# A change to a kernel

A Trainium2 kernel in raw Bass. Each change is traced through the code before it is run; then its result is given, and at the end why.

## The inputs

From the reference program:

~~~python
D_MODEL = 1024
BATCH = 1
SEQ = 512
DEPTH = 1
GRID_W = 64
CTX_LEN = 256
RET_HEADS = 4
RET_DK = 128
RET_DV = 128
RET_CHUNK = 128
GLA_HEADS = 4
GLA_DK = 64
GLA_DV = 128
GLA_RANK = 16
GLA_TAU = 16.0
GLA_CHUNK = 64
RET_WIDTH = RET_HEADS * RET_DV
GLA_WIDTH = GLA_HEADS * GLA_DV
D_MIX = RET_WIDTH + GLA_WIDTH
D_FF = 2816
N_MOD = 9
ROPE_BASE = 10000.0
EPS = 1e-6
IN_WIDTHS = (RET_HEADS * RET_DK, RET_HEADS * RET_DK, RET_WIDTH, RET_WIDTH,
             GLA_HEADS * GLA_DK, GLA_HEADS * GLA_DK, GLA_WIDTH, GLA_WIDTH, GLA_RANK, GLA_RANK)
IN_COLS = sum(IN_WIDTHS)
IN_SPLITS = tuple(int(v) for v in np.cumsum(IN_WIDTHS)[:-1])
N_ATTN_HEADS = 8
HEAD_DIM = 64
ATTN_WIDTH = N_ATTN_HEADS * HEAD_DIM
N_RG_BLOCKS = 8
RG_WIDTH = 512
RG_BLOCK = RG_WIDTH // N_RG_BLOCKS
MIX_WIDTH = ATTN_WIDTH + RG_WIDTH
IN_COLS_2 = 3 * ATTN_WIDTH + 2 * RG_WIDTH
DILATED_PATTERNS = ((128, 1), (512, 4), (2048, 16))
BAND_BLOCK = 64
ROPE_THETA = 10000.0
CONV_WIDTH = 4
RG_C = 8.0
def setup_inputs(seed=0):
    out = dict(first_inputs(seed))
    for name, value in second_inputs(seed + 1).items():
        if name != "x":
            out[name + "_2"] = value
    return out
def setup_inputs(seed=0):
    import zlib
    import numpy as np
    out = dict(_drawn_inputs(seed))
    spreads = {}
    factors = {'norm1_w': 5.843,
     'ret_norm_w': 6.61,
     'gla_norm_w': 6.976,
     'norm3_w': 6.271,
     'rg_a_b_2': 8.0,
     'rg_x_b_2': 8.0,
     'norm_cross_g_2': 8.0,
     'norm_mem_g_2': 6.988,
     'norm_mlp_g_2': 5.491}
    for name, (base, spread) in spreads.items():
        noise = np.random.default_rng([zlib.crc32(name.encode()), seed]).standard_normal(out[name].shape)
        drawn = base * np.exp(spread * noise) if base else spread * noise
        out[name] = jnp.asarray(drawn.astype(out[name].dtype))
    for name, factor in factors.items():
        out[name] = (out[name] * factor).astype(out[name].dtype)
    return out
~~~

## The kernel

This version passes the check below. Parts that the changes do not touch are left out, as marked.

~~~python
import math
from contextlib import ExitStack
import numpy as np
import concourse.bass as bass
from concourse import mybir
P = 128
D = 1024
KC = D // P
LAT, CTX = 512, 256
TOK = LAT + CTX
HALF = TOK // 2
DFF = 2816
# ... lines 13 to 19 left out
PANEL = KC * P
# ... lines 21 to 30 left out
P_WIN = P_FFN1 + N_FFN
P_WOUT = P_WIN + 28
# ... lines 33 to 58 left out
DH = 64
P_BUFS = 8
# ... lines 61 to 66 left out
TILES = TOK // P
LT = LAT // P
HEADS = 4
# ... lines 70 to 77 left out
def build(nc, x_t, ctx_t, cond, ada_t, vecs, panels, lr_w, gate_w, decays, rope_grid, u_tab, level_masks, diag2, ident_h,
          ada_p, cond_t, mem_t, positions, rope_pp_h, window_bias, rg_w, out):
    f32, f32r, bf16, i32 = mybir.dt.float32, mybir.dt.float32r, mybir.dt.bfloat16, mybir.dt.int32
    ACT, ALU, AX = mybir.ActivationFunctionType, mybir.AluOpType, mybir.AxisListType
    ds = bass.ds
    with ExitStack() as stack:
        KB = 1024
        origin = -(-nc.sbuf_base // 64) * 64
        def at(name, cols, offset, dt=f32, rows=P):
            return nc.alloc_sbuf_tensor_at(name, [rows, cols], dt, offset=origin + offset)
        R_RAW, R_HI, R_LO, R_XL, R_XC, R_H, R_G = 0, 16 * KB, 32 * KB, 48 * KB, 64 * KB, 72 * KB, 120 * KB
        R_TMP, R_ADA, R_VEC = 168 * KB, 180 * KB, 202 * KB
# ... lines 90 to 101 left out
        ada_x = [at(f"ada_x{k}", D, R_G + (40 + 4 * k) * KB) for k in range(ADA_FIRST - ADA_PE)]
        ada_row = at("ada_row", 512, R_G + 6 * KB)
        ada_w = at("ada_w", ADA_RING * D, R_ADA)
        cond_b = at("cond_b", 2 * D, R_ADA + 12 * KB)
        cond_s = at("cond_s", 2 * KC, R_TMP + 10 * KB)
        cond_w = at("cond_w", 32 * KC, R_TMP + 10 * KB + 128)
        ada_prod = at("ada_prod", D, R_ADA + 20 * KB, bf16)
        vec = at("vec", N_VEC, R_VEC)
        mods = at("mods", 2 * NMOD * KC, R_VEC + 800)
        scales = at("scales", 5 * KC, R_VEC + 1408)
        gates = at("gates", 4 * KC, R_VEC + 1664)
        eps_zero = at("eps_zero", 2, R_VEC + 1792)
# ... lines 114 to 119 stand in the diff
        ident = at("ident", P, R_VEC + 5440)
        rq = at("rq", HEADS * LAT, R_G)
        rk = at("rk", HEADS * TOK, R_G + 8 * KB)
        rg = at("rg", HEADS * LAT, R_G + 20 * KB)
# ... lines 124 to 126 left out
        rv = at("rv", LT * 512, R_ADA)
        gv = at("gv", LT * 512, R_ADA + 8 * KB)
        gq = at("gq", 2 * LAT, R_ADA + 16 * KB)
        rv_c = at("rv_c", 2 * 512, R_XC)
# ... lines 131 to 145 left out
        o_sb = at("o_sb", LAT, R_TMP + 6 * KB)
        o_sq = at("o_sq", LAT, R_ADA + 20 * KB)
        o_pair = [o_sb, at("o_pair1", LAT, R_TMP + 10 * KB)]
        f_pair = [o_sq, at("f_pair1", LAT, R_ADA + 16 * KB)]
        s_gla = at("s_gla", 2 * TILES * LAT, R_G)
# ... lines 151 to 188 left out
        def bank(b, n=512, c0=0):
            return ps[:, b * 512 + c0:b * 512 + c0 + n]
        sems = {}
        def sem(name):
            sems[name] = stack.enter_context(nc.semaphore(name))
            return sems[name]
        raw_ready = [sem(f"raw_ready{s}") for s in range(RING)]
        hi_done, lo_done, panel_done = sem("hi_done"), sem("lo_done"), sem("panel_done")
        ada_ready = [sem(f"ada_ready{s}") for s in range(ADA_RING)]
        ada_used = sem("ada_used")
        x_loaded, vec_loaded, cond_loaded, consts = sem("x_loaded"), sem("vec_loaded"), sem("cond_loaded"), sem("consts")
        cond_ready = sem("cond_ready")
        ada_loaded = [sem(f"ada_loaded{kc}") for kc in range(KC)]
        adax_loaded = [sem(f"adax_loaded{k}") for k in range(ADA_FIRST - ADA_PE)]
        ada_rows_done, ada_copied = sem("ada_rows_done"), sem("ada_copied")
        condt_loaded, condt_ready, ada_mods = sem("condt_loaded"), sem("condt_ready"), sem("ada_mods")
        act_chain, dve_chain = sem("act_chain"), sem("dve_chain")
        mods_ready = sem("mods_ready")
        silu_done, up_evac, ghi_done, g_ready, down_evac = (sem(n) for n in ("silu_done", "up_evac", "ghi_done", "g_ready", "down_evac"))
        sq_ready, sum_done, stats_ready, root_ready, diag_ready, rstd_ready, xn_ready, hhi_done, h_ready = (
            sem(n) for n in ("sq_ready", "sum_done", "stats_ready", "root_ready", "diag_ready", "rstd_ready", "xn_ready", "hhi_done",
                             "h_ready"))
        out_done = sem("out_done")
        small_loaded = sem("small_loaded")
        mem_loaded, pos_loaded, win2_evac, cs_arg, cs_ready, rope2_done, bias_loaded, rg_loaded, cq_evac = (
            sem(n) for n in ("mem_loaded", "pos_loaded", "win2_evac", "cs_arg", "cs_ready", "rope2_done", "bias_loaded", "rg_loaded", "cq_evac"))
        a_scores, a_max, a_exp, a_prob, a_trans, a_copied, a_values = (
            sem(n) for n in ("a_scores", "a_max", "a_exp", "a_prob", "a_trans", "a_copied", "a_values"))
        rg_conv, rg_gates, rg_sig, rg_la, rg_exp, rg_v, rg_root, rg_hid = (
            sem(n) for n in ("rg_conv", "rg_gates", "rg_sig", "rg_la", "rg_exp", "rg_v", "rg_root", "rg_hid"))
        ls_exp, lsig_ready = sem("ls_exp"), sem("lsig_ready")
        lr_lo_done = sem("lr_lo_done")
        lr_split, lr_pe, lr_act, gate_act, gate_dve = (sem(n) for n in ("lr_split", "lr_pe", "lr_act", "gate_act", "gate_dve"))
# ... lines 222 to 233 stand in the diff
        def done(p):
            return p + RING + 1
        def token_cols(T):
# ... lines 237 to 253 left out
        def vcol(name, j=0, n=1):
            return vec[:, VEC_AT[name] + j:VEC_AT[name] + j + n]
# ... lines 256 to 306 left out
        def prob_row(N, n=LAT, c0=0):
            sl = N % P_BUFS
            half, sl = (prob_a, sl) if sl < P_BUFS // 2 else (prob_b, sl - P_BUFS // 2)
# ... lines 310 to 331 left out
        def scores_of(a):
            return s_gla[:, a * TILES * LAT:(a + 1) * TILES * LAT].rearrange("p (j i) -> p j i", j=TILES)
        @block.sync
        def _(sp):
# ... lines 336 to 340 left out
            sp.dma_start(ident[:, :], ident_h).then_inc(small_loaded, 16)
# ... lines 342 to 362 left out
            sp.wait_ge(out_done, 16 * KC)
        @block.gpsimd
        def _(pool):
# ... lines 366 to 371 stand in the diff
                            pool.wait_ge(qk_ready, n)
                        h = 2 ** (u - 1)
                        for d in range(2):
                            c = (d if h < P else 2 + d) * LAT
                            src = cum[:, c:c + LAT].rearrange("p (n h) -> p n h", h=2 * h)
                            ref = src[:, :, h - 1 + d:h + d].broadcast_to([P, LAT // (2 * h), 2 * h])
# ... lines 378 to 380 left out
            pool.memset(ones_k[:, :], 1.0 / D).then_inc(consts, 1)
            pool.memset(eps_t, EPS).then_inc(consts, 1)
            pool.memset(zero_t, 0.0).then_inc(consts, 1)
            pool.memset(cond_w[:, :], 0.0).then_inc(consts, 1)
            def low_part(s, p):
                pool.wait_ge(hi_done, p + 1)
                sl = slice(s * PANEL, (s + 1) * PANEL)
                pool.tensor_tensor(wlo[:, sl], raw[:, sl], whi[:, sl].bitcast(f32), ALU.subtract).then_inc(lo_done, 1)
# ... lines 389 to 393 left out
            with pool.Fori(1, P_WOUT // RING) as i:
                for s in range(RING):
                    low_part(s, i * RING + s)
            low_part(0, P_WOUT)
            low_part(1, P_WOUT + 1)
            gla_distances()
            low_part(2, P_WOUT + 2)
            low_part(3, P_WOUT + 3)
            with pool.Fori(P_WOUT // RING + 1, N_PANELS // RING) as i:
# ... lines 403 to 405 left out
        def _(act):
            chain = [0]
            def link(ins):
                chain[0] += 1
                ins.then_inc(act_chain, 1)
                act.wait_ge(act_chain, chain[0])
            def round_panel(s, turn, p_done=None):
                act.wait_ge(raw_ready[s], turn * 16)
                if p_done is not None:
                    act.wait_ge(panel_done, done(p_done))
                sl = slice(s * PANEL, (s + 1) * PANEL)
                act.activation(whi[:, sl], raw[:, sl], ACT.Copy).then_inc(hi_done, 1)
# ... lines 418 to 431 left out
            def square_both(kc):
# ... lines 433 to 439 left out
                act.activation(plain[:, 0:LAT], x, ACT.Square).then_inc(sq_ready, 1)
                act.activation(scaled[:, 0:LAT], x, ACT.Square, scale=vcol("final_norm_w", kc))
                act.activation(scaled[:, LAT:TOK], mem, ACT.Square).then_inc(sq_ready, 1)
            def norm(m):
                if m.n == 4:
                    act.wait_ge(means_ready, 1)
                    act.activation(rms[:, :], rms[:, :], ACT.Sqrt).then_inc(root_ready, 2)
                else:
                    act.wait_ge(stats_ready, m.n + 1)
                    act.activation(rms[:, 0:m.T // P], bank(4, m.T // P), ACT.Sqrt, bias=eps_t).then_inc(root_ready, 1)
# ... lines 450 to 468 left out
            def hidden_up(G):
# ... lines 470 to 472 left out
                def hidden(i, early=False):
                    for u in range(f_per):
# ... lines 475 to 485 left out
                        act.wait_ge(panel_done, done(G["p_up"] + i * RING + u * per_f))
# ... lines 487 to 513 left out
                follow(KC - 2)
                follow(KC - 1)
            def head_out(j):
                act.wait_ge(o_ready, j + 1)
# ... lines 518 to 529 stand in the diff
                act.wait_ge(panel_done, done(P_WOUT - 1))
                src = rg[:, j * LAT:(j + 1) * LAT]
                act.activation(o_hi[:, j * LAT:(j + 1) * LAT], src, ACT.Copy).then_inc(ohi_done, 1)
            def gate_step(n):
# ... lines 534 to 538 left out
                elif 2 <= n < 6:
# ... lines 540 to 543 left out
                    for b in range(2):
                        ins = act.activation(gate_y[:, b * HALF:(b + 1) * HALF], bank(1 + 4 * hp + 2 * b, HALF), ACT.Identity,
                                             bias=vcol(("gla_gate_b_f", "gla_gate_b_b")[d], hp))
                    link(ins)
                    link(act.activation(gate_e[:, :], gate_y[:, :], ACT.Abs))
                    link(act.activation(gate_e[:, :], gate_e[:, :], ACT.Exp, scale=-1.0))
                    act.activation(gate_e[:, :], gate_e[:, :], ACT.Ln, bias=1.0).then_inc(gate_act, 1)
# ... lines 551 to 553 left out
            def projected(n, b):
                kind, first, n_p = WIN[n]
                round_for(P_WIN, P_WOUT, first, n_p)
                act.wait_ge(panel_done, done(P_WIN + first + n_p - 1))
                j = first % 4
                if kind == "rq":
                    act.activation(rq[:, j * LAT:(j + 1) * LAT], bank(b), ACT.Copy, scale=P ** -0.5).then_inc(win_evac, 1)
                elif kind in ("rk", "gk"):
                    j = first - 20 if kind == "gk" else j
                    dst = (rk if kind == "rk" else gk)[:, j * TOK:(j + 1) * TOK]
                    act.activation(dst, bank(b, TOK), ACT.Copy).then_inc(win_evac, 1)
                elif kind == "gq":
                    j = first - 22
                    act.activation(gq[:, j * LAT:(j + 1) * LAT], bank(b), ACT.Copy, scale=64 ** -0.5).then_inc(win_evac, 1)
                elif kind in ("rg", "gg"):
                    dst = (rg if kind == "rg" else gg)[:, j * LAT:(j + 1) * LAT]
                    act.activation(dst, bank(b), ACT.Silu).then_inc(win_evac, 1)
                else:
                    if kind == "rv":
                        act.wait_ge(gate_dve, 4)
                    lat, ctx = (rv, rv_c) if kind == "rv" else (gv, gv_c)
                    for t in range(TILES):
                        dst = lat[:, t * 512:(t + 1) * 512] if t < LT else ctx[:, (t - LT) * 512:(t - LT + 1) * 512]
                        ins = act.activation(dst, bank(V_BANKS[kind][t]), ACT.Copy)
                    ins.then_inc(win_evac, 1)
            def input_projection():
# ... lines 580 to 583 left out
                for n in range(WIN_ALONE):
# ... lines 585 to 589 left out
                    if n == WIN_CONTEXT:
                        act.wait_ge(u_loaded, 16)
                        act.wait_ge(lsig_ready, 1)
                        act.wait_ge(panel_done, done(P_WIN + WIN[WIN_CONTEXT - 1][1]))
                        backward_decays(0)
                        forward_decays(0)
            def backward_decays(j):
                if j:
                    act.wait_ge(decay_made, j)
                act.activation(decay_b[:, 0:UW], u_sb[:, :], ACT.Exp, scale=nlsig[:, j:j + 1])
                act.activation(decay_b[:, UW:], u_sb[:, 256:], ACT.Exp, bias=nlsig_ctx[:, j:j + 1], scale=nlsig[:, j:j + 1])
            def forward_decays(j):
                if j:
                    act.wait_ge(s_evac, 6 * j)
                act.activation(decay_f[:, 0:UW], u_sb[:, :], ACT.Exp, scale=lsig[:, j:j + 1])
                act.activation(decay_f[:, UW:], u_sb[:, 256:], ACT.Exp, bias=lsig_ctx[:, j:j + 1], scale=lsig[:, j:j + 1]).then_inc(exp_ready, 1)
            def retention():
                for j in range(HEADS):
                    if j + 1 < HEADS:
                        backward_decays(j + 1)
                    head_out(j)
# ... lines 611 to 617 stand in the diff
                act.dma_start(diag2_sb[:, :], diag2).then_inc(masks_loaded, 16)
                context_factors(0)
                for j in range(HEADS):
                    head_hi(j)
            def queries_keys(hp):
                if hp:
# ... lines 624 to 629 stand in the diff
                for u in range(1, TOP + 1):
                    factors(0, u)
                    if u == 1:
                        queries_keys(0)
# ... lines 634 to 655 left out
            def factors(hp, u):
# ... lines 657 to 659 left out
                act.activation(v[:, :, 0, :], v[:, :, 0, :], ACT.Exp, scale=-1.0)
                act.activation(v[:, :, 1, :], v[:, :, 1, :], ACT.Exp).then_inc(x_ready, 1)
            def unit_copy(hp, u):
                for m in ((-1,) if u == 2 else (TOP - 1,) if u == TOP else ()) + ((TOP,) if u == TOP else ()):
                    act.wait_ge(unit_ready, n_unit(hp, m))
                    if hp:
                        act.wait_ge(o_ready, HEADS + 2)
                    else:
                        act.wait_ge(mix_ready, HEADS)
# ... lines 669 to 681 left out
            def pair_out(hp):
                for a in range(2):
                    act.wait_ge(o_ready, HEADS + 2 * hp + a + 1)
                    if hp:
                        act.wait_ge(mix_ready, HEADS + a + 1)
                    else:
                        act.wait_ge(mix_ready, HEADS)
                    act.activation(o_pair[a][:, :], bank(5 + 2 * a), ACT.Copy).then_inc(o_copied, 1)
                    act.activation(f_pair[a][:, :], bank(5 + 2 * a), ACT.Square).then_inc(osq_ready, 1)
            def pair_root(hp):
                act.wait_ge(var_ready, HEADS + hp + 1)
                act.activation(head_rms[:, :], bank(NORM_BANKS[0], 2 * LT), ACT.Sqrt, bias=eps_t, scale=float(D // P)).then_inc(oroot_ready, 1)
            def pair_hi(hp):
                for a in range(2):
                    j = HEADS + 2 * hp + a
                    act.wait_ge(o_scaled, j + 1)
                    act.activation(o_hi[:, j * LAT:(j + 1) * LAT], o_pair[a][:, :], ACT.Copy).then_inc(ohi_done, 1)
            def input_projection2():
# ... lines 700 to 702 left out
                for n, (kind, first, n_p) in enumerate(WIN2):
                    round_for(P_WIN2, P_WOUT2, first, n_p)
                    act.wait_ge(panel_done, done(P_WIN2 + first + n_p - 1))
# ... lines 706 to 728 left out
            def rg_step(c, step):
                if step == 0:
# ... lines 731 to 733 left out
                    for z in range(2):
                        sl = slice(z * LAT, (z + 1) * LAT)
# ... lines 736 to 738 left out
                elif step == 1:
                    act.wait_ge(rg_la, c + 1)
                    link(act.activation(rg_t[:, :], rg_r[:, :], ACT.Tanh))
                    act.activation(rg_r[:, :], rg_r[:, :], ACT.Exp, scale=-1.0).then_inc(rg_exp, 1)
                else:
                    act.wait_ge(rg_v, c + 1)
                    act.activation(rg_t[:, :], rg_t[:, :], ACT.Sqrt).then_inc(rg_root, 1)
            def rg_split():
                act.wait_ge(panel_done, done(P_WOUT2 - 1))
                for c in range(4):
                    act.activation(o_hi[:, (4 + c) * LAT:(5 + c) * LAT], ru[:, c * LAT:(c + 1) * LAT], ACT.Copy).then_inc(ohi_done, 1)
            def exponential(A, n):
                N = A["n0"] + n
                sl = N % P_BUFS
# ... lines 753 to 757 left out
                act.activation(row, src, ACT.Exp, bias=stat[:, sl:sl + 1], scale=float(A["dk"]) ** -0.5,
                               accum_out=stat[:, P_BUFS + sl:P_BUFS + sl + 1]).then_inc(a_exp, 1)
# ... lines 760 to 849 left out
        def _(dve):
            chain = [0]
            def link(ins):
                chain[0] += 1
                ins.then_inc(dve_chain, 1)
                dve.wait_ge(dve_chain, chain[0])
# ... lines 856 to 881 left out
            def token_factors(m):
                if m.n == 4:
# ... lines 884 to 887 left out
                    dve.tensor_scalar(rms[:, 2 * LT:LT + TILES], bank(4, 2, 2 * LT), EPS, None, ALU.add).then_inc(means_ready, 1)
                    dve.wait_ge(root_ready, 5)
                    dve.reciprocal(rms[:, :], rms[:, :]).then_inc(diag_ready, 2)
# ... lines 891 to 893 left out
                dve.reciprocal(rms[:, 0:n], rms[:, 0:n]).then_inc(diag_ready, 1)
            def norm(m):
# ... lines 896 to 898 left out
                for kc in range(KC + 1):
# ... lines 900 to 906 left out
                    if kc > 0 and not m.last:
# ... lines 908 to 911 left out
                        for j, (_, n, c0, _) in enumerate(m.segs()):
                            sl = slice(m.at(k, c0), m.at(k, c0) + n)
# ... lines 914 to 921 left out
                if m.n == 4:
                    dve.wait_ge(rstd_ready, 5)
                    for kc in range(KC):
                        x = x_lat[:, kc * LAT:(kc + 1) * LAT]
                        dve.scalar_tensor_tensor(x, x, vcol("final_norm_w", kc), bank(5), ALU.mult, ALU.mult).then_inc(xn_ready, 1)
            def hidden_up(G):
# ... lines 928 to 930 left out
                with dve.Fori(0, G["g"] // f_per) as i:
                    for u in range(f_per):
# ... lines 933 to 940 left out
                        dve.wait_ge(panel_done, done(G["p_up"] + i * RING + (u + 1) * per_f - 1))
# ... lines 942 to 951 left out
            def hidden_down(G):
# ... lines 953 to 955 left out
                def output(o, c):
                    dve.wait_ge(panel_done, done(G["p_down"] + o))
# ... lines 958 to 968 left out
                if G["last"]:
                    for o in range(KC):
# ... lines 971 to 973 left out
                        elif o:
# ... lines 975 to 979 left out
            def log_sigmoids():
# ... lines 981 to 983 left out
                link(dve.reciprocal(w, w))
# ... lines 985 to 993 left out
                dve.tensor_scalar(lsig_ctx[:, :], lsig[:, 0:4], float(CTX), None, ALU.mult)
                dve.tensor_scalar(nlsig_ctx[:, :], nlsig[:, :], -float(LAT), None, ALU.mult).then_inc(lsig_ready, 1)
            def residual(p0, o0, gate, m):
                for o in range(KC):
                    dve.wait_ge(panel_done, done(p0 + o))
# ... lines 999 to 1001 left out
                        ins = dve.tensor_tensor(dst, bank(2 * (o % RING)), dst, ALU.add)
                    else:
                        ins = dve.scalar_tensor_tensor(dst, bank(2 * (o % RING)), gates[:, gate * KC + o:gate * KC + o + 1], dst, ALU.mult, ALU.add)
# ... lines 1005 to 1023 stand in the diff
            def head_lo(j):
                dve.wait_ge(ohi_done, j + 1)
                sl = slice(j * LAT, (j + 1) * LAT)
                src = rg[:, sl] if j < HEADS else o_pair[j % 2][:, :]
                dve.tensor_tensor(o_lo[:, sl], src, o_hi[:, sl].bitcast(f32), ALU.subtract).then_inc(mix_ready, 1)
            def input_projection():
# ... lines 1030 to 1038 left out
                for j in range(8):
                    dve.wait_ge(win_evac, j + 1 if j < 4 else j + 5)
                    dst = rq[:, j * LAT:(j + 1) * LAT] if j < 4 else rk[:, (j - 4) * TOK:(j - 4) * TOK + LAT]
                    if j:
                        dve.wait_ge(rope_done, j)
                    link(dve.stream_shuffle(rope_tmp[:, :], dst, SWAP16))
# ... lines 1045 to 1050 stand in the diff
                C = [cum[:, j * LAT:(j + 1) * LAT] for j in range(4)]
                f, b = gf[:, hp * TOK:(hp + 1) * TOK], gb[:, hp * TOK:(hp + 1) * TOK]
                if hp == 0:
                    dve.wait_ge(s_ready, 3 * TILES)
# ... lines 1055 to 1085 left out
            def retention():
                def decays_of(j):
                    dve.wait_ge(exp_ready, j + 1)
                    link(dve.tensor_tensor(decay_f[:, 0:UW], decay_f[:, 0:UW], decay_b[:, 0:UW], ALU.min))
                    dve.tensor_tensor(decay_f[:, 384:384 + P], decay_f[:, 384:384 + P], ident[:, :], ALU.add)
# ... lines 1091 to 1093 left out
                for j in range(HEADS):
                    for t in range(TILES):
                        n = j * TILES + t
# ... lines 1097 to 1101 left out
                            .then_inc(s_evac, 1)
                        if j:
                            head_norm_step(j - 1, t)
                    if j + 1 < HEADS:
# ... lines 1106 to 1117 stand in the diff
            def gla():
                dve.wait_ge(masks_loaded, 32)
                dve.wait_ge(win_evac, len(WIN))
                dve.wait_ge(mix_ready, HEADS)
                def scaled(hp, u):
# ... lines 1123 to 1126 left out
                    if u > 1:
                        dve.wait_ge(qk_copied, hp + 1)
# ... lines 1129 to 1139 left out
                def masked(hp, u):
                    dve.wait_ge(unit_ready, n_unit(hp, u))
                    if hp:
                        dve.wait_ge(o_ready, HEADS + 2)
                    if u:
                        dve.wait_ge(unit_dve, hp * (MASKED + 1) + u)
                    for a in range(2):
                        c0 = a * TILES * LAT
                        dst = s_gla[:, c0:c0 + LT * (LAT + P)].rearrange("p (t i) -> p t i", t=LT)[:, :, 0:P]
                        src = bank(unit_bank(u, a)).rearrange("p (t i) -> p t i", t=LT)
                        which = diag2_sb[:, :] if u == 0 else masks[:, (u - 1) * P:u * P]
                        which = which.rearrange("p (o i) -> p o i", o=1).broadcast_to([P, LT, P])
                        ins = dve.tensor_tensor(dst, src, which, ALU.mult) if u == 0 else dve.copy_predicated(dst, which, src)
# ... lines 1153 to 1158 stand in the diff
                        eye = ident[:, :].rearrange("p (o i) -> p o i", o=1).broadcast_to([P, LT, P])
                        r = head_rms[:, a * LT:(a + 1) * LT].rearrange("p (t o) -> p t o", o=1).broadcast_to([P, LT, P])
# ... lines 1161 to 1167 stand in the diff
                        link(dve.scalar_tensor_tensor(o, o, vcol("gla_norm_w", j), bank(NORM_BANKS[a]), ALU.mult, ALU.mult))
                        dve.tensor_tensor(o, o, gg[:, j * LAT:(j + 1) * LAT], ALU.mult).then_inc(o_scaled, 1)
                        dve.wait_ge(o_scaled, HEADS + j + 1)
# ... lines 1171 to 1232 left out
            def attention(A):
                if A is SELF:
                    dve.wait_ge(bias_loaded, 16)
                scale = float(A["dk"]) ** -0.5
                for n in range(A["n"] + 1):
                    N = A["n0"] + n
                    if n < A["n"]:
                        sl = N % P_BUFS
# ... lines 1241 to 1251 left out
                        dve.tensor_scalar(top, top, -scale, None, ALU.mult).then_inc(a_max, 1)
                    if n >= 1:
                        sl = (N - 1) % P_BUFS
# ... lines 1255 to 1265 left out
            def low_output(A, c):
                dve.wait_ge(ohi_done, A["s0"] + c + 1)
                sl = slice(c * LAT, (c + 1) * LAT)
                dve.tensor_tensor(o_lo[:, sl], bank(4 + c % 2), o_hi[:, sl].bitcast(f32), ALU.subtract).then_inc(mix_ready, 1)
# ... lines 1270 to 1280 left out
            def rg_gated(c):
                dve.wait_ge(rg_sig, c + 1)
                for z in range(2):
                    sl = slice(z * LAT, (z + 1) * LAT)
# ... lines 1285 to 1288 left out
            def rg_scans(c):
# ... lines 1290 to 1299 left out
                sl = slice(c * LAT, (c + 1) * LAT)
                dve.tensor_tensor(ru[:, sl], rg_h[:, 0:LAT], ry[:, sl], ALU.mult).then_inc(rg_hid, 1)
                dve.wait_ge(rg_hid, c + 1)
            def rg_split():
                for c in range(4):
                    dve.wait_ge(ohi_done, 8 + c + 1)
                    sl = slice((4 + c) * LAT, (5 + c) * LAT)
# ... lines 1307 to 1376 left out
        def _(pe):
# ... lines 1378 to 1445 left out
            def rounded_first(s, cols, at_):
# ... lines 1447 to 1456 left out
                ins.then_inc(panel_done, 1)
            def hidden_up(G, h_base):
# ... lines 1459 to 1462 left out
                def panel(i, s):
# ... lines 1464 to 1468 left out
                    panel_product(s, 2 * s, h_hi, h_lo, cols, at_=at_).then_inc(panel_done, 1)
# ... lines 1470 to 1479 left out
            def hidden_down(G):
                cols = halves(G["T"])
                f_end = G["f0"] + G["g"] + 2
                with pe.Fori(0, KC // RING) as i:
                    for c in range(RING):
# ... lines 1485 to 1488 left out
                        panel_product(c, 2 * c, g_hi, g_lo, cols, n_k=G["g"], ready=ready, at_=hidden_at).then_inc(panel_done, 1)
# ... lines 1490 to 1504 left out
            def gate_step(n):
                if n == 1:
                    pe.wait_ge(lr_lo_done, 1)
                    for kc in range(KC):
                        w = slice(kc * LR_COLS, (kc + 1) * LR_COLS)
# ... lines 1510 to 1514 left out
                elif 2 <= n < 6:
# ... lines 1516 to 1519 left out
                    r = slice(32 * d, 32 * d + 16)
# ... lines 1521 to 1524 left out
                elif n == 7:
                    pe.wait_ge(gate_act, 4)
            def project(n, b0, last_use):
# ... lines 1528 to 1531 left out
                if free:
                    pe.wait_ge(win_evac, free)
                for b in banks:
                    last_use[b] = n + 1
                for c in range(n_p):
                    p = P_WIN + first + c
                    pe.wait_ge(lo_done, p + 1)
                    if kind in V_BANKS:
# ... lines 1540 to 1551 stand in the diff
                last_use = {}
                for j in range(HEADS):
                    def scores(j, t):
                        n = j * TILES + t
                        if n >= 2:
                            pe.wait_ge(s_evac, n - 1)
                        pe.matmul(bank(n % 2), rk[:, j * TOK + t * P:j * TOK + (t + 1) * P], rq[:, j * LAT:(j + 1) * LAT],
                                  start=True, stop=True).then_inc(s_ready, 1)
                    def values(t):
# ... lines 1561 to 1580 stand in the diff
                    if hp == 0 and u == 0:
                        pe.wait_ge(oroot_ready, HEADS)
                    if u == -1:
                        pe.wait_ge(qk_ready, n_scaled(hp, 0))
                    if u > 0:
                        pe.wait_ge(qk_ready, n_scaled(hp, u))
                    if hp and u == TOP:
                        pe.wait_ge(o_scaled, HEADS + 2)
# ... lines 1589 to 1592 left out
                    elif v == -1:
                        pe.wait_ge(unit_act, 3 * hp + 1)
                    elif v <= MASKED:
                        pe.wait_ge(unit_dve, hp * (MASKED + 1) + v + 1)
                    o = (u % 2) * LAT
                    for t in range(2 if u == -1 else LT):
                        for d in range(2 if u == -1 else 1):
                            for a in range(2):
                                r = slice(64 * a, 64 * a + 64)
# ... lines 1602 to 1616 left out
                def values(hp):
                    pe.wait_ge(unit_dve, (hp + 1) * (MASKED + 1))
                    pe.wait_ge(unit_act, 3 * (hp + 1))
                    for a in range(2):
                        j = 2 * hp + a
                        if hp:
                            pe.wait_ge(o_scaled, HEADS + a + 1)
                        for t in range(TILES):
                            v = gv[:, t * 512 + j * P:t * 512 + (j + 1) * P] if t < LT else gv_c[:, (t - LT) * 512 + j * P:(t - LT) * 512 + (j + 1) * P]
                            ins = pe.matmul(bank(5 + 2 * a), v, s_gla[:, (a * TILES + t) * LAT:(a * TILES + t + 1) * LAT],
                                            start=t == 0, stop=t == TILES - 1)
                        ins.then_inc(o_ready, 1)
                def pair_stats(hp):
                    pe.wait_ge(osq_ready, HEADS + 2 * hp + 2)
                    for a in range(2):
                        for t in range(LT):
# ... lines 1633 to 1639 stand in the diff
                for u in range(-1, TOP + 1):
                    unit(0, u)
                values(0)
                for u in range(-1, TOP + 1):
# ... lines 1644 to 1651 left out
            def input_projection2():
                first_pair(P_WIN2, (0, 2), H_BEFORE[4], token_cols(LAT))
                last_use = {0: 1, 2: 2}
                for n, (kind, first, n_p) in enumerate(WIN2[2:], 2):
# ... lines 1656 to 1663 left out
                    for c in range(n_p):
                        p = P_WIN2 + first + c
                        pe.wait_ge(lo_done, p + 1)
                        if kind in V_BANKS:
                            t0, tiles = (0, LT) if kind == "v" else (LT, 2)
                            panel_rows(p % RING, 2 * c, banks, tiles=tiles, t0=t0, first=c == 0, last=c == n_p - 1)\
                                .then_inc(panel_done, 1)
                        else:
                            panel_product(p % RING, b0, h_hi, h_lo, cols).then_inc(panel_done, 1)
# ... lines 1673 to 1681 left out
            def transposes(A, m):
                N = A["n0"] + m
# ... lines 1684 to 1689 left out
            def self_attention():
                pe.wait_ge(win2_evac, len(WIN2))
                pe.wait_ge(rope2_done, 8)
                def values(j):
                    if j >= 2:
                        pe.wait_ge(mix_ready, SELF["s0"] + j - 1)
# ... lines 1696 to 1712 left out
            def cross_attention():
                def values(hd):
                    pe.wait_ge(mix_ready, max(CROSS["s0"] + hd - 1, CROSS["s0"]))
# ... lines 1716 to 1740 left out
            def cross_queries():
                first_pair(P_CQ, (0, 2), H_BEFORE[5], token_cols(LAT))
                for j in range(2, 4):
                    pe.wait_ge(lo_done, P_CQ + j + 1)
                    panel_product(j, 2 * j, h_hi, h_lo, token_cols(LAT)).then_inc(panel_done, 1)
                pe.wait_ge(cq_evac, 4)
            def cross_output():
                for c in range(RING):
# ... lines 1749 to 1752 left out
                    ins.then_inc(panel_done, 1)
            def residual(p0, o0, a_hi, a_lo, n_k, ready):
                with pe.Fori(0, KC // RING) as i:
                    for c in range(RING):
                        pe.wait_ge(down_evac, o0 + i * RING + c + RING + 1)
                        pe.wait_ge(lo_done, p0 + i * RING + c + 1)
                        panel_product(c, 2 * c, a_hi, a_lo, token_cols(LAT), n_k=n_k, ready=ready if c == 0 else None,
                                      at_=merged_at).then_inc(panel_done, 1)
            pe.sem_inc(panel_done, RING)
# ... lines 1762 to 1812 left out
def window_tables():
# ... lines 1814 to 1818 left out
    bias = np.where(times > 0, np.log(np.maximum(times, 1)) * DH ** 0.5, -1e30)
    bias = bias.reshape(LT, P, LAT).transpose(1, 0, 2).reshape(P, LT * LAT)
# ... lines 1821 to 1836 left out
    at = [0]
# ... lines 1838 to 1861 left out
    for c0 in range(1536, 2048, P):
# ... lines 1863 to 1867 left out
    for c0 in (2304, 2304 + P, 2048, 2048 + P, *range(3072, 3584, P)):
# ... lines 1869 to 1875 left out
    for c0 in range(1536, 2560, P):
        put(w2, 0, KC, c0)
    for c0 in (0, 512):
# ... lines 1879 to 1882 left out
    for c0 in range(0, 512, P):
# ... lines 1884 to 1939 left out
~~~

## The check

Each version is built for the chip and then run in the instruction-level simulator with its race detector on. The run must end, and the outputs must be finite and agree with the reference within bounds. A version can fail by a data race, a semaphore race, a deadlock, NaN or inf, wrong values, a read of memory that it has not written, or a refusal by the build. The simulator fills memory that was never written with NaN and refuses most reads of bytes that still belong to an earlier tile. The race detector takes semaphore waits and drains, with what follows from them, as order. Queue order serves between TensorE's matmuls and transposes, except in the row-tile case below; on another engine it does not order a compute instruction's write after an earlier compute instruction's read, whatever the distance. It also counts as data races, when nothing orders them, two engines on one PSUM bank and 32-partition quadrant, reads included; two matmuls from different row tiles of one tiling mode into one bank and quadrant; and two Pool instructions in which different Q7 cores both read or both write the same 16 partitions, the cores being counted from each operand's start partition. A wait on an engine's compute instruction covers its earlier compute instructions. Most reads of SBUF or PSUM bytes last written under another tensor's name are refused, padding included.

## Change 1, to the kernel above

~~~diff
--- before.py
+++ after.py
@@ -114,6 +114,7 @@
         eps_t, zero_t = eps_zero[:, 0:1], eps_zero[:, 1:2]
         head_rms = at("head_rms", 2 * LT, R_VEC + 2336)
         rms = at("rms", LT + TILES, R_VEC + 5952)
+        v_sum = at("v_sum", TILES * HEADS, R_VEC + 4992)
         ones_k = at("ones_k", P, R_VEC + 1824)
         lr_raw = at("lr_raw", KC * LR_COLS, R_VEC + 2368)
         gate_sb = at("gate_sb", 256, R_VEC + 3904, rows=LR_COLS)
@@ -222,12 +223,12 @@
         win_evac, rope_loaded, rope_done, u_loaded, masks_loaded = (
             sem(n) for n in ("win_evac", "rope_loaded", "rope_done", "u_loaded", "masks_loaded"))
         decay_made, exp_ready, s_ready, s_evac, pv_done = (sem(n) for n in ("decay_made", "exp_ready", "s_ready", "s_evac", "pv_done"))
-        o_ready, o_copied, mean_ready, o_centred, osq_ready, var_ready, oroot_ready, o_scaled, ohi_done, mix_ready = (
-            sem(n) for n in ("o_ready", "o_copied", "mean_ready", "o_centred", "osq_ready", "var_ready", "oroot_ready",
+        o_ready, o_copied, osq_ready, var_ready, oroot_ready, o_scaled, ohi_done, mix_ready = (
+            sem(n) for n in ("o_ready", "o_copied", "osq_ready", "var_ready", "oroot_ready",
                              "o_scaled", "ohi_done", "mix_ready"))
         means_ready = sem("means_ready")
         cum_ready, hdiag_ready, spread_ready = sem("cum_ready"), sem("hdiag_ready"), sem("spread_ready")
-        qk_copied = sem("qk_copied")
+        qk_copied, v_centred = sem("qk_copied"), sem("v_centred")
         d_ready, x_ready, qk_ready, unit_ready, unit_dve, unit_act, ctx_arg, ctx_exp = (
             sem(n) for n in ("d_ready", "x_ready", "qk_ready", "unit_ready", "unit_dve", "unit_act", "ctx_arg", "ctx_exp"))
         block = stack.enter_context(nc.Block())
@@ -366,6 +367,7 @@
             def gla_distances():
                 for hp in range(2):
                     pool.wait_ge(cum_ready, hp + 1)
+                    pool.wait_ge(panel_done, done(P_WOUT - 1))
                     for u in range(1, TOP + 1):
                         n = n_scaled(hp, u - 2) if u > 1 else hp * (TOP + 1)
                         if n:
@@ -518,12 +520,13 @@
                 if j:
                     act.wait_ge(o_scaled, j)
                 act.activation(o_sb[:, :], bank(2), ACT.Copy).then_inc(o_copied, 1)
-            def head_squares(j):
-                act.wait_ge(o_centred, j + 1)
-                act.activation(o_sq[:, :], o_sb[:, :], ACT.Square).then_inc(osq_ready, 1)
+                if j:
+                    act.wait_ge(var_ready, j)
+                act.activation(o_sq[:, :], bank(2), ACT.Square).then_inc(osq_ready, 1)
             def head_root(j):
                 act.wait_ge(var_ready, j + 1)
-                act.activation(o_sq[:, :], bank(4), ACT.Sqrt, bias=eps_t, scale=float(D // P)).then_inc(oroot_ready, 1)
+                c = j % 2 * LT
+                act.activation(head_rms[:, c:c + LT], bank(4, LT, c), ACT.Sqrt, bias=eps_t, scale=float(D // P)).then_inc(oroot_ready, 1)
             def head_hi(j):
                 act.wait_ge(o_scaled, j + 1)
                 act.wait_ge(pv_done, 6 * HEADS)
@@ -611,7 +614,6 @@
                     if j + 1 < HEADS:
                         forward_decays(j + 1)
                     projected(FILL[j], FILL_BANK)
-                    head_squares(j)
                     head_root(j)
                 act.wait_ge(pv_done, 6 * HEADS)
                 act.dma_start(masks[:, :], level_masks).then_inc(masks_loaded, 16)
@@ -624,6 +626,7 @@
                     act.wait_ge(osq_ready, HEADS + 2)
                 else:
                     act.wait_ge(win_evac, len(WIN))
+                    act.wait_ge(o_scaled, HEADS)
                 act.activation(bank(QK_BANKS[0]), gq[:, hp * LAT:(hp + 1) * LAT], ACT.Copy)
                 act.activation(bank(QK_BANKS[1]), gk[:, hp * TOK:hp * TOK + LAT], ACT.Copy).then_inc(qk_copied, 1)
             def gla():
@@ -1005,19 +1008,16 @@
                     ins.then_inc(down_evac, 1)
                     if o:
                         add_squares(m, o)
-            def head_centre(j):
-                dve.wait_ge(mean_ready, j + 1)
-                dve.scalar_tensor_tensor(o_sb[:, :], bank(3), -float(D // P), o_sb[:, :], ALU.mult, ALU.add).then_inc(o_centred, 1)
-                dve.wait_ge(o_centred, j + 1)
             def head_norm_step(j, t):
-                if t < LT:
-                    if t == 0:
-                        dve.wait_ge(oroot_ready, j + 1)
-                    sl = slice(t * P, (t + 1) * P)
-                    link(dve.reciprocal(o_sq[:, sl], o_sq[:, sl]))
-                elif t == LT:
-                    link(dve.scalar_tensor_tensor(o_sb[:, :], o_sb[:, :], vcol("ret_norm_w", j), o_sq[:, :], ALU.mult, ALU.mult))
-                else:
+                c = j % 2 * LT
+                if t == 0:
+                    dve.wait_ge(oroot_ready, j + 1)
+                    dve.reciprocal(head_rms[:, c:c + LT], head_rms[:, c:c + LT]).then_inc(hdiag_ready, 1)
+                elif t == 3:
+                    dve.wait_ge(spread_ready, j + 1)
+                    dve.wait_ge(o_copied, j + 1)
+                    link(dve.scalar_tensor_tensor(o_sb[:, :], o_sb[:, :], vcol("ret_norm_w", j), bank(7), ALU.mult, ALU.mult))
+                elif t == 4:
                     gate = rg[:, j * LAT:(j + 1) * LAT]
                     dve.tensor_tensor(gate, o_sb[:, :], gate, ALU.mult).then_inc(o_scaled, 1)
                     dve.wait_ge(o_scaled, j + 1)
@@ -1045,6 +1045,16 @@
                     link(dve.tensor_tensor(rope_tmp[:, :], rope_tmp[:, :], rope_cs[:, LAT:2 * LAT], ALU.mult))
                     link(dve.tensor_tensor(dst, dst, rope_cs[:, 0:LAT], ALU.mult))
                     dve.tensor_tensor(dst, dst, rope_tmp[:, :], ALU.add).then_inc(rope_done, 1)
+                dve.wait_ge(win_evac, 13)
+                parts = ((rv, 0, LT * HEADS), (rv_c, LT * HEADS, TILES * HEADS))
+                for v, c0, c1 in parts:
+                    ins = dve.tensor_reduce(out=v_sum[:, c0:c1], in_=v[:, :].rearrange("p (t e) -> p t e", e=P), axis=AX.X, op=ALU.add)
+                link(ins)
+                for v, c0, c1 in parts:
+                    v = v[:, :].rearrange("p (t e) -> p t e", e=P)
+                    mean = v_sum[:, c0:c1].rearrange("p (t o) -> p t o", o=1).broadcast_to([P, c1 - c0, P])
+                    ins = dve.scalar_tensor_tensor(v, mean, -1.0 / P, v, ALU.mult, ALU.add)
+                ins.then_inc(v_centred, 1)
             def scan(dst, src, n):
                 return dve.tensor_tensor_scan(dst, src, zero_t.to_broadcast([P, n]), 0.0, ALU.add, ALU.add)
             def pair_sums(hp):
@@ -1106,12 +1116,10 @@
                         decays_of(j + 1)
                     else:
                         pair_sums(0)
-                    head_centre(j)
                 last_sum(0)
-                for t in range(LT):
-                    head_norm_step(HEADS - 1, t)
+                head_norm_step(HEADS - 1, 0)
                 context_scaled(0)
-                for t in range(LT, TILES):
+                for t in range(1, TILES):
                     head_norm_step(HEADS - 1, t)
                 for j in range(HEADS):
                     head_lo(j)
@@ -1153,6 +1161,7 @@
                     ins.then_inc(unit_dve, 1)
                 def pair_factors(hp):
                     dve.wait_ge(oroot_ready, HEADS + hp + 1)
+                    dve.wait_ge(o_scaled, HEADS)
                     link(dve.reciprocal(head_rms[:, :], head_rms[:, :]))
                     for a in range(2):
                         dst = f_pair[a][:, :].rearrange("p (t i) -> p t i", i=P)
@@ -1161,7 +1170,7 @@
                         ins = dve.scalar_tensor_tensor(dst, eye, float(D), r, ALU.mult, ALU.mult)
                     ins.then_inc(hdiag_ready, 1)
                 def pair_scaled(hp):
-                    dve.wait_ge(spread_ready, hp + 1)
+                    dve.wait_ge(spread_ready, HEADS + hp + 1)
                     for a in range(2):
                         j = 2 * hp + a
                         o = o_pair[a][:, :]
@@ -1540,12 +1549,19 @@
                         panel_rows(p % RING, 2 * c, banks, first=c == 0, last=c == n_p - 1).then_inc(panel_done, 1)
                     else:
                         panel_product(p % RING, b0, h_hi, h_lo, token_cols(T)).then_inc(panel_done, 1)
-            def head_mean(j):
-                pe.wait_ge(o_copied, j + 1)
-                pe.matmul(bank(3), ones_k[:, :], o_sb[:, :], start=True, stop=True).then_inc(mean_ready, 1)
-            def head_square_mean(j):
+            def head_stats(j):
                 pe.wait_ge(osq_ready, j + 1)
-                pe.matmul(bank(4), ones_k[:, :], o_sq[:, :], start=True, stop=True).then_inc(var_ready, 1)
+                for t in range(LT):
+                    ins = pe.matmul(bank(4, 1, j % 2 * LT + t), o_sq[:, t * P:(t + 1) * P], ones_k[:, 0:1], start=True, stop=True)
+                ins.then_inc(var_ready, 1)
+            def head_spread(j):
+                pe.wait_ge(hdiag_ready, j + 1)
+                if j:
+                    pe.wait_ge(o_scaled, j)
+                for t in range(LT):
+                    c = j % 2 * LT + t
+                    ins = pe.transpose(bank(7, P, t * P), head_rms[:, c:c + 1].broadcast_to([P, P]), ident[:, :])
+                ins.then_inc(spread_ready, 1)
             def retention():
                 pe.wait_ge(win_evac, WIN_ALONE)
                 pe.wait_ge(rope_done, 8)
@@ -1561,20 +1577,25 @@
                         n = j * TILES + t
                         pe.wait_ge(s_evac, n + 1)
                         v = rv[:, t * 512 + j * P:t * 512 + (j + 1) * P] if t < LT else rv_c[:, (t - LT) * 512 + j * P:(t - LT) * 512 + (j + 1) * P]
+                        if t == 0 and j:
+                            pe.wait_ge(osq_ready, j)
                         return pe.matmul(bank(2), v, s_ring[n % 2][:, :], start=t == 0, stop=t == TILES - 1)
                     if j == 0:
                         scores(0, 0)
+                        pe.wait_ge(v_centred, 1)
                     for t in range(1, TILES):
                         scores(j, t)
                         values(t - 1).then_inc(pv_done, 1)
+                        if j and t == 2:
+                            head_spread(j - 1)
                     values(TILES - 1).then_inc(pv_done, 1)
                     pe.wait_ge(pv_done, TILES * (j + 1))
                     pe.sem_inc(o_ready, 1)
                     project(FILL[j], FILL_BANK, last_use)
-                    head_mean(j)
                     if j + 1 < HEADS:
                         scores(j + 1, 0)
-                    head_square_mean(j)
+                    head_stats(j)
+                head_spread(HEADS - 1)
             def gla():
                 pe.wait_ge(win_evac, len(WIN))
                 def unit(hp, u):
@@ -1633,7 +1654,7 @@
                             ins = pe.matmul(bank(NORM_BANKS[0], 1, a * LT + t), f_pair[a][:, t * P:(t + 1) * P], ones_k[:, 0:1], start=True, stop=True)
                     ins.then_inc(var_ready, 1)
                 def pair_spread(hp):
-                    pe.wait_ge(hdiag_ready, hp + 1)
+                    pe.wait_ge(hdiag_ready, HEADS + hp + 1)
                     for a in range(2):
                         ins = pe.matmul(bank(NORM_BANKS[a]), ones_k[:, :], f_pair[a][:, :], start=True, stop=True)
                     ins.then_inc(spread_ready, 1)
~~~

### Trace

1. The hunks in order.
 - A new tensor `v_sum`, 24 fp32 columns at R_VEC+4992.
 - Semaphores `mean_ready` and `o_centred` go; `v_centred` comes.
 - Pool's `gla_distances` gains a `panel_done` wait.
 - ACT's `head_out` also squares bank 2 into `o_sq`; `head_squares` goes; `head_root` writes 4 columns of `head_rms` from bank 4.
 - `queries_keys(0)` gains a wait on `o_scaled`.
 - DVE loses `head_centre`; `head_norm_step` gets new steps with bank 7; rv and rv_c are centred after the rope loop; the last head's steps are reordered; the pair wait on `spread_ready` is shifted by HEADS (on PE the one on `hdiag_ready`).
 - PE: `head_stats` writes bank 4, `head_spread` writes bank 7, and waits on `osq_ready` and `v_centred` appear.

2. Space. `v_sum` covers R_VEC+4992 to 5088. `gate_sb` ends at 3904+1024 = 4928 and `ident` begins at 5440, so the printed neighbours do not touch it. Small tensors in the left-out lines could lie between; those lines decide and are not printed.

3. Centring shapes. rv has 4·512 = 2048 columns, 16 groups of 128, for `v_sum[:, 0:16]`. rv_c has 1024 columns, 8 groups, for `[:, 16:24]`. A group is one head of one token tile, matching the slice `t * 512 + j * P`. The update is mean·(-1/128)+v. The output o is a linear sum over tokens of v, so centring v over its 128 features centres o over its partitions. This equals the removed subtraction.

4. Does `win_evac >= 13` cover rv? The rope loop takes rq at counts 1 to 4 and rk at 9 to 12. The printed panel columns put 1536..2048 (rg) in a separate group of four, which fits counts 5 to 8, so rv fits as unit 13. The WIN table itself is left out. The waits increase on one ACT-incremented semaphore. rv's evacuation waits for `gate_dve >= 4`; those DVE steps are in lines not printed, but the rope loop and `retention`'s printed head leave their natural place before the loop.

5. Centring order on DVE. The second reduce is linked, and a wait on an engine's compute instruction covers its earlier compute instructions, so both sums are finished before the reads. The last update increments `v_centred`; PE waits after `scores(0, 0)` and before the first `values`. That score matmul needs neither rv nor centring, and DVE needs nothing from PE here. No cycle.

6. Bank 2. For j=0, values 0..5 complete, `pv_done` is 6, `o_ready` 1; ACT copies, then squares. For j=1, `values(0)` waits `osq_ready >= 1`, which covers the earlier copy too. For j=3 it waits 3. PE never writes bank 2 while ACT reads it.

7. `o_sq` and `o_sb` reuse. Head 1's square waits `var_ready >= 1`, so PE's four stats matmuls of head 0 have read `o_sq`. Head 1's copy waits `o_scaled >= 1`, so DVE has finished with `o_sb`. DVE's step 3 waits `o_copied >= j+1` for the new data.

8. Bank 4. Could `head_stats(1)` write columns 4..7 while ACT reads columns 0..3 of the same bank? The bank × quadrant counts, as the Trainium skill's PSUM page says. `head_stats(1)` waits `osq_ready >= 2`; the second square follows `head_root(0)` in ACT's program, so that read is covered. `start=True` clears only has_written bits, not data (same page), so single-column matmuls leave the earlier columns. The values are sum/1024, and the Sqrt scale of 8 turns that into the mean over 128.

9. `head_rms` reuse. Head 2 writes columns 0..3 again after `var_ready >= 3`. PE's `head_spread(0)` is earlier in PE's order than `head_stats(2)`, and it waited for `hdiag_ready >= 1`, so reader and reciprocal are both covered. Pair 0's root waits `var_ready >= 5`, after `head_spread(3)`.

10. Spread. The transpose takes a [P, 1] column broadcast to [P, P]; in.T times identity puts token i's factor in column i on every partition. Output is fp32 in PSUM, four blocks of 128 filling bank 7. The DVE product reads `o_sb` from SBUF and one PSUM tensor, which is legal.

11. Bank 7 reuse. `head_spread(1)` waits `o_scaled >= 1`, after DVE's read for head 0; head 3's waits 3. `FILL_BANK` and `QK_BANKS` are not printed. ACT's write in `queries_keys(0)` comes after `o_scaled >= 4`. PE's GLA units need `qk_ready`, raised by DVE after its retention work; `values(0)` into bank 7 follows `unit_dve`.

12. Deadlock, middle head j=1. DVE after tile 0 waits `oroot_ready >= 1`; that needs `head_stats(0)`, issued before PE's t=1. At t=2 PE does `scores(1,2)`, `values(1)` and then the spread, which needs `hdiag_ready >= 1` from DVE's tile 0. DVE's tile 3 needs `scores(1,3)`, after the spread and needing only tile 1's evacuation; then step 3 finds `spread_ready >= 1`. It closes.

13. Last head. DVE runs `pair_sums(0)`, `last_sum(0)`, then step 0 with `oroot_ready >= 4`, giving hdiag 4. PE, past `head_stats(3)`, spreads with `o_scaled >= 3`. `context_scaled(0)` comes between but PE's spread needs nothing from it. DVE then gets `spread_ready >= 4`. Pair counts become 5 and 6 for both semaphores, matching HEADS+hp+1.

14. What order left with `head_centre(3)`? It waited for a matmul issued after `project(FILL[3])`, so DVE's later work and what it released followed that projection. Pool's distances now wait for `done(P_WOUT - 1)` themselves. The projection needs `lo_done` only up to P_WOUT, produced before `gla_distances` on Pool, so no cycle. `last_sum(0)` itself no longer follows the projection until step 0. Its destination and waits are left out, though its name and `C` point to `cum`, whose first parts `pair_sums` already wrote before the old wait. DVE's scaling after step 0 regains order through `oroot_ready >= 4`.

15. Weighing. The new counts, shapes and reuses agree. The riskiest new access is bank 7 written by `head_spread`, closed between heads by `pe.wait_ge(o_scaled, j)`. The remaining exposure is a race on an unseen address, in `last_sum` or `v_sum`. The forecast is a pass.

Verdict before the run: it passes the check (chance of passing: 77 in 100).

### Result

The version passed the check. It also gave the right result on a Trainium2 chip.

## Why change 1 passed

A near version failed with a data race:

~~~text
RaceCondition: Single-core race (core 0)
WRITE(d_lv_123) without proper synchronization with prior op READ(h_lo_55) which is PE instruction #4264, but this WRITE is only synchronized with PE instructions through #4244.
Prior Instruction I-9352 :  PE Matmult out=[dt.float32@ps_set+2560:[[4096, 128], [1, 512]]] in=[dt.float32r@h_lo_55_set+3072:[[6144, 128], [1, 512]], dt.float32r@whi_50_set+3840:[[4096, 128], [1, 128]]] start_tensor_calc=False stop_tensor_calc=False tile_size=(128, 128) tile_position=(0, 0) 
[cut]
~~~

From that version to this one:

~~~diff
--- before.py
+++ after.py
@@ -368,4 +368,5 @@
                 for hp in range(2):
                     pool.wait_ge(cum_ready, hp + 1)
+                    pool.wait_ge(panel_done, done(P_WOUT - 1))
                     for u in range(1, TOP + 1):
                         n = n_scaled(hp, u - 2) if u > 1 else hp * (TOP + 1)
~~~

The change could most easily have broken where an order was lost by removal. Before it, `head_centre(3)` made DVE wait on `mean_ready`, raised by a PE matmul issued after `project(FILL[3], FILL_BANK, last_use)`. `last_sum(0)` came next, and it likely raises the `cum_ready` that Pool awaits; its body is left out. So Pool's distances followed every window projection. Centring rv and rv_c removes that wait.

The near version shows the cost. A write of `d_lv` is not ordered after a PE matmul that reads `h_lo`: #4264, against a known order only through #4244. The writer is likely Pool in `gla_distances`, since the one differing line sits there; the message does not name its engine. The matmul's weights start at `whi` column 3840, which is slot 3 of four 1024-column slots. `low_part(0, P_WOUT)` puts P_WOUT in slot 0, so slot 3 fits panel P_WOUT-1.

`pool.wait_ge(panel_done, done(P_WOUT - 1))` restores the order. PE raises `panel_done` once per panel, and by the check's stated rule a wait on an engine's compute instruction covers its earlier compute instructions. It cannot block: those panels need `lo_done` up to P_WOUT, which Pool produced before `gla_distances`. The simulator and a chip run both passed.

The trace in hindsight. The forecast was right. Step 14 decided it: it asked what order left with `head_centre(3)`, and found Pool's new wait and why no cycle forms. It did not name the pair `h_lo` and `d_lv`, whose overlap is in left-out lines, and step 15 ranked bank 7 as riskier.

Step 11's claim that DVE raises `qk_ready` after its retention work is unsupported: `context_scaled(0)` runs inside `retention`, before the last head's read of bank 7, and its body is left out. Steps 2, 4, 11 and part of 14 rested on left-out lines: neighbours of `v_sum`, the WIN table, the bank constants and the body of `last_sum`. The simulator's pass settles for the checker the doubts over `v_sum` and `last_sum`.

To carry over. When a change deletes a wait on one engine, follow what that engine later signals and check whether a third engine that reuses an operand's bytes relied on the deleted wait for its order.
